# A change to a kernel

A Trainium2 kernel in raw Bass. Each change is traced through the code before it is run; then its result is given, and at the end why.

## The inputs

From the reference program:

~~~python
D_MODEL = 1024
BATCH = 1
SEQ = 512
DEPTH = 2
HEAD_DIM = 64
PLE_DIM = 256
GRID_W = 64
ROPE_THETA = 10000.0
RMS_EPS = 1e-6
D_FF = 2816
A_HEADS = 12
A_KV_HEADS = 4
A_GROUP = A_HEADS // A_KV_HEADS
A_RADIUS = 128
B_PAIRS = ((128, 1), (512, 4), (2048, 16))
B_SLOTS = 4
B_HEADS = B_SLOTS * len(B_PAIRS)
C_HEADS = D_MODEL // HEAD_DIM
NA_KH = 8
NA_KW = 16
A_Q = A_HEADS * HEAD_DIM
A_KV = A_KV_HEADS * HEAD_DIM
B_W = B_HEADS * HEAD_DIM
AB_IN = A_Q + 2 * A_KV + 3 * B_W
AB_OUT = A_Q + B_SLOTS * HEAD_DIM
C_IN = 3 * C_HEADS * HEAD_DIM
C_OUT = C_HEADS * HEAD_DIM
N_EVEN = (DEPTH + 1) // 2
N_ODD = DEPTH // 2
NEG_INF = -1e30
DEPTH_2 = 1
EPS = 1e-6
D_MIX = D_MODEL
HG_HEADS = 4
HG_DK = 128
HG_DV = 128
HG_WIDTH = HG_HEADS * HG_DV
HG_CHUNK = 64
NSA_HEADS = 8
NSA_KV_GROUPS = 2
NSA_HD = 64
NSA_WIDTH = NSA_HEADS * NSA_HD
NSA_KV = NSA_KV_GROUPS * NSA_HD
CMP_BLOCK = 32
CMP_STRIDE = 16
CMP_HIDDEN = 256
SEL_BLOCK = 64
N_SEL = 16
WINDOW = 512
Q_BLOCK = 128
TOP_K = 8
def setup_inputs(seed=0):
    out = dict(first_inputs(seed))
    for name, value in second_inputs(seed + 1).items():
        if name != "x":
            out[name + "_2"] = value
    return out
def setup_inputs(seed=0):
    import zlib
    import numpy as np
    out = dict(_drawn_inputs(seed))
    spreads = {}
    factors = {'sink_a': 56.32,
     'norm1_g_2': 2.969,
     'hg_norm_g_2': 16.467,
     'cmp_pos_k_2': 8.0,
     'cmp_b1_k_2': 60.97,
     'cmp_pos_v_2': 14.085,
     'cmp_b1_v_2': 64.0,
     'final_g_2': 7.93,
     'norm2_g_2': 4.7,
     'router_bias_2': 3.366}
    for name, (base, spread) in spreads.items():
        noise = np.random.default_rng([zlib.crc32(name.encode()), seed]).standard_normal(out[name].shape)
        drawn = base * np.exp(spread * noise) if base else spread * noise
        out[name] = __import__('jax').numpy.asarray(drawn.astype(out[name].dtype))
    for name, factor in factors.items():
        out[name] = (out[name] * factor).astype(out[name].dtype)
    return out
~~~

## The kernel

This version passes the check below. Parts that the changes do not touch are left out, as marked.

~~~python
from contextlib import ExitStack, contextmanager
import numpy as np
import concourse.bass as bass
from concourse import mybir
ALU = mybir.AluOpType
ACT = mybir.ActivationFunctionType
AX = mybir.AxisListType
F32 = mybir.dt.float32
F32R = mybir.dt.float32r
I32 = mybir.dt.int32
P = 128
T = 512
TT = T // P
D = 1024
KD = D // P
# ... lines 16 to 22 left out
N_EXP = 64
EXP_H = 256
TOP_K = 8
MAX_BLOCKS = T * TOP_K // P + N_EXP
# ... lines 27 to 34 left out
NORMS = ["ffn1_0", "mix_0", "ffn2_0", "ple_0", "ffn1_1", "mix_1", "ffn2_1", "ple_1", "first", "norm1", "norm2", "final"]
# ... lines 36 to 44 left out
for _l in range(2):
    PHASES += [(f"gu_{_l}_0", 2 * NF), (f"down_{_l}_0", KD * len(DOWN))]
    PHASES += [("in_ab", 20), ("v_ab", 8), ("out_ab", 8)] if _l == 0 else [("in_c", 16), ("v_c", 8), ("out_c", 8)]
    PHASES += [(f"gu_{_l}_1", 2 * NF), (f"down_{_l}_1", KD * len(DOWN)), (f"pg_{_l}", 8), (f"pp_{_l}", 2)]
PHASES += [("in_2", 20), ("tok_2", 8), ("cmp", 8), ("out_2", 8), ("shared", 6)]
WHOLE = ("cmp", "shared")
BASE, CUT = {}, {}
_at = _cut = 0
for _name, _n in PHASES:
    assert _n % 2 == 0
# ... lines 55 to 61 stand in the diff
for _l in range(2):
    for _k in range(2):
        STAGE_PHASES[f"ffn{_k + 1}_{_l}"] = [f"gu_{_l}_{_k}", f"down_{_l}_{_k}"]
    STAGE_PHASES[f"ple_{_l}"] = [f"pg_{_l}", f"pp_{_l}"]
class Chain:
    def __init__(self, eng, sem):
        self.eng, self.sem, self.n, self.turn = eng, sem, 0, None
    def __call__(self, ins):
        ins.then_inc(self.sem, 1)
        self.n += 1
        self.eng.wait_ge(self.sem, self.n if self.turn is None else self.turn + self.n)
# ... lines 73 to 84 left out
def block_kernel(nc, dr, out, stop_at=None):
    with ExitStack() as ctx:
# ... lines 87 to 99 left out
        with ExitStack() as overlay:
            hid_buf = overlay.enter_context(nc.sbuf_tensor("hid", [P, 2 * NF * T], F32R))
# ... lines 102 to 108 left out
        mask = sb("mask", 3072)
# ... lines 110 to 121 left out
        mod = sb("mod", 64)
        ps_t = ctx.enter_context(nc.psum_tensor("ps", [P, 8 * T], F32))
        h, xn, mixed = tiles(h_buf[:, :], T), tiles(xn_buf[:, :], T), tiles(mixed_buf[:, :], T)
        x_hi, x_lo = tiles(x_hi_buf[:, :], T), tiles(x_lo_buf[:, :], T)
        stage, w_hi, w_lo = ([b[:, s * UNIT:(s + 1) * UNIT] for s in range(2)] for b in (stage_buf, w_hi_buf, w_lo_buf))
        hid_hi, hid_lo = tiles(hid_buf[:, 0:NF * T], T), tiles(hid_buf[:, NF * T:2 * NF * T], T)
        p_buf, p_hi, p_lo = big[:, 8 * T:10 * T], hid_buf[:, 10 * T:12 * T], hid_buf[:, 12 * T:14 * T]
        sq, sil, tmp = tiles(sq_buf[:, :], T), tiles(sil_buf[:, :], T), tiles(tmp_buf[:, :], T)
# ... lines 130 to 138 stand in the diff
            a, n = COLS[name]
            return cols[:, a:a + n]
        consts_in = sem("consts_in")
# ... lines 142 to 153 left out
        xn_ready = sem("xn_ready")
        x_hi_ready = sem("x_hi_ready")
# ... lines 156 to 165 left out
        NORM_N = {n: k for k, n in enumerate(NORMS)}
# ... lines 167 to 175 left out
        def plan_a():
            q, kk = tiles(big[:, 0:12 * T], T), tiles(big[:, 12 * T:20 * T], T)
            v = tiles(big[:, 20 * T:20 * T + 4 * D], D)
            units = []
# ... lines 180 to 193 left out
        def plan_b():
            q, kk = tiles(big[:, 0:12 * T], T), tiles(big[:, 12 * T:20 * T], T)
            v = tiles(big[:, 20 * T:20 * T + 4 * D], D)
            units = []
# ... lines 198 to 214 left out
        def plan_c():
            q, kk = tiles(big[:, 0:8 * T], T), tiles(big[:, 8 * T:16 * T], T)
            v = tiles(big[:, 16 * T:16 * T + 4 * D], D)
            units = []
# ... lines 219 to 239 left out
        def plan_n():
# ... lines 241 to 243 left out
            units = []
# ... lines 245 to 260 left out
        for name, units, sc_banks, pt_banks in (("a", plan_a(), (0, 1, 2), (3, 4)), ("b", plan_b(), (0,), (3,)),
                                                ("c", plan_c(), (0, 1, 2), (3, 4)), ("n", plan_n(), (0,), (3,))):
            ATT[name] = dict(
                units=units, sc=sc_banks, pt=pt_banks,
# ... lines 265 to 290 left out
        tab = {n: sem(f"tab_{n}") for n in (
# ... lines 292 to 297 left out
        raw_upper = [sem(f"raw_upper{j}") for j in range(3)]
        raw_parted = [sem(f"raw_parted{j}") for j in range(3)]
# ... lines 300 to 312 left out
        RAW = 2048
        raw = [big[:, 12288:14336], big[:, 14336:16384], xn_buf[:, 0:RAW]]
        raw_hi = [hid_buf[:, 2 * j * RAW:(2 * j + 1) * RAW] for j in range(3)]
        raw_lo = [hid_buf[:, (2 * j + 1) * RAW:(2 * j + 2) * RAW] for j in range(3)]
# ... lines 317 to 327 left out
        before, iota_t = mask[:, 0:P], mask[:, P:P + T]
        iota_e2 = mask[:, 640:704]
        slot_no, tok_no = mask[:, 704:705], mask[:, 705:709]
        tab_sb = mask[:, 1024:1024 + 2 * MAX_BLOCKS + 8].rearrange("p (b c) -> p b c", c=2)
        tab_f = mask[:, 1280:1280 + MAX_BLOCKS + 4]
# ... lines 333 to 367 left out
        def _(sp):
            sp.dma_start(h_buf[:, :], dr["xT"]).then_inc(consts_in, 16)
# ... lines 370 to 372 left out
            def first_two(phase):
                base, cut = BASE[phase][0], CUT[phase]
                for s in range(2):
                    if phase == "out_2":
                        sp.wait_ge(units_done, base + s - 1)
                    elif base:
                        sp.wait_ge(parted, cut + s - 1)
                    load(phase, 0, s)
            def others(phase):
                (base, n), cut = BASE[phase], CUT[phase]
                if n > 2:
                    with sp.Fori(1, n // 2) as i:
                        for s in range(2):
                            if phase in WHOLE:
                                sp.wait_ge(units_done, i * 2 + (base + s - 1))
                            else:
                                sp.wait_ge(parted, i * 2 + (cut + s - 1))
                            load(phase, i, s)
            def stream(phase):
                first_two(phase)
                others(phase)
            def load_ada(m, first):
                if not first:
                    sp.wait_ge(ada["used"], m + 1 - ADA_S)
                sp.dma_start(ada_w[m % ADA_S], dr["ada"][m, :, :]).then_inc(ada_in[m % ADA_S], 16)
# ... lines 398 to 405 left out
            def att_mask(name, ap, n, after=None):
                if after is not None:
                    sp.wait_ge(*after)
                sp.dma_start(mask[:, 0:n], dr[ap]).then_inc(ATT[name]["mask_in"], 16)
            for st in STAGES:
# ... lines 411 to 414 left out
                elif st.startswith("ple"):
                    l = st[-1]
                    sp.wait_ge(h_ready, NORM_H[f"ple_{l}"])
                    sp.dma_start(p_buf, dr["pT"][int(l), :, :]).then_inc(p_in, 16)
                    stream(f"pg_{l}")
                    stream(f"pp_{l}")
                elif st == "mix_0":
                    att_mask("a", "mask_ab", 2560)
                    stream("in_ab")
                    stream("v_ab")
                    first_two("out_ab")
                    sp.wait_ge(units_done, u("v_ab") + 8)
                    for m in ADA_UNITS[st]:
                        load_ada(m, m < ADA_S)
                    others("out_ab")
                elif st == "mix_1":
                    att_mask("c", "mask_c", 64, (h_ready, H_AT["mix_0"]))
                    stream("in_c")
                    stream("v_c")
                    first_two("out_c")
                    sp.wait_ge(units_done, u("v_c") + 8)
                    for hd in range(16):
                        if hd >= 2:
                            sp.wait_ge(ATT["c"]["sc_read"], TT * (hd - 1))
                        b = 64 + 1024 * (hd % 2)
# ... lines 440 to 447 stand in the diff
                    stream("tok_2")
                    sp.wait_ge(h_ready, H_AT["mix_1"])
                    sp.dma_start(mask[:, 0:1024], dr["mask_h"]).then_inc(hg["mask_in"], 16)
                    stream("cmp")
# ... lines 452 to 468 stand in the diff
                    turns = sp.value_load(n_turns[0:1, 0:1], min_val=1, max_val=MAX_BLOCKS // 2)
                    def load_raw(e, j):
                        src = dr["exp_dn" if j == 2 else "exp_gu"][bass.ds(e, 1), :, :].rearrange("a p n -> p (a n)")
                        sp.dma_start(raw[j], src if j == 2 else src[:, j * RAW:(j + 1) * RAW]).then_inc(raw_in[j], 16)
                    def expert_of(b):
                        return sp.value_load(dr["block_e"][0:1, b], min_val=0, max_val=N_EXP - 1)
                    sp.wait_ge(tab["tok_out"], 16)
                    sp.wait_ge(units_done, u("shared") + 4)
# ... lines 477 to 482 stand in the diff
                    with sp.Fori(0, turns) as i:
                        for s in range(2):
                            e1, e2 = expert_of(bass.ds(i * 2 + (s + 1), 1)), expert_of(bass.ds(i * 2 + (s + 2), 1))
                            for j in range(2):
                                sp.wait_ge(raw_parted[j], i * 2 + (s + 2) if j == 0 else i * 4 + (2 * s + 4))
                                load_raw(e2, j)
                            sp.wait_ge(raw_parted[2], i * 2 + (s + 1))
                            load_raw(e1, 2)
            if stop_at is None:
                sp.wait_ge(xn_ready, KD * len(NORMS))
# ... lines 493 to 498 left out
        def _(pe):
# ... lines 500 to 524 left out
            def dense(phase, operand):
                for s in range(2):
                    unit_waits(phase, 0, s)
                    wh, wl = tiles(w_hi[s], P), tiles(w_lo[s], P)
                    for k in range(KD):
                        if s == 0:
                            pe.wait_ge(x_hi_ready, PART_AT[operand] + k + 1)
                        nc.tensor.matmul(ps[:, s, :], wh[:, k, :], x_hi[:, k, :], start=(k == 0), stop=False)
                        nc.tensor.matmul(ps[:, s, :], wl[:, k, :], x_hi[:, k, :], start=False, stop=False)
                for s in range(2):
                    for k in range(KD):
                        if s == 0:
                            pe.wait_ge(x_ready, PART_AT[operand] + k + 1)
# ... lines 538 to 548 left out
            def token_major(phase):
                U, units = BASE[phase]
# ... lines 551 to 567 left out
            def ffn(st):
# ... lines 569 to 572 left out
                U = u(phase)
# ... lines 574 to 586 left out
            def attention(name):
                a = ATT[name]
                units, ns, np_ = a["units"], len(a["sc"]), len(a["pt"])
# ... lines 590 to 665 left out
            def compress():
                U = u("cmp")
# ... lines 668 to 690 left out
                                o, a, b = ps[0:N_CMP, 5, g * HD:g * HD + HD], hb[:, j, g * 31:g * 31 + 31], w2[:, j, :]
                            last = nc.tensor.matmul(o, a, b, start=(j == 0), stop=(j == 1))
                    last.then_inc(cm["kv"], 1)
# ... lines 694 to 699 stand in the diff
            def token_major_tokens():
                for t in range(TT):
                    if t >= 2:
                        pe.wait_ge(tab["tok_sb"], t - 1)
                    for k in range(KD):
                        last = nc.tensor.transpose(ps[:, 2 * (t % 2) + k // 4, (k % 4) * P:(k % 4) * P + P],
                                                   xn[:, k, t * P:t * P + P], eye[:, :])
                    last.then_inc(tab["tok_ps"], 1)
            def ranks():
                pe.wait_ge(tab["sel"], 1)
                pe.wait_ge(tab["const_in"], 16)
# ... lines 711 to 718 left out
                last.then_inc(tab["rank"], 1)
            def turn_tokens(s, n):
                pe.wait_ge(gathered[s], n[0])
                if n[1] is not None:
# ... lines 723 to 726 left out
            def gate_up(s, n):
                pe.wait_ge(bk["xt"], n + 1)
                for j in range(2):
                    pe.wait_ge(raw_parted[j], n + 1 if j == 0 else 2 * n + 2)
# ... lines 731 to 747 left out
            def routed():
                pe.wait_ge(tab["ready"], 1)
                turns_n = pe.value_load(n_turns[0:1, 0:1], min_val=1, max_val=MAX_BLOCKS // 2)
# ... lines 751 to 755 left out
                with pe.Fori(0, turns_n) as i:
                    for s in range(2):
# ... lines 758 to 764 left out
                        pe.wait_ge(raw_parted[2], i * 2 + (s + 1))
                        pe.wait_ge(bk["ol"], i * 2 + (s + 1))
                        wh, wl = tiles(raw_hi[2], D), tiles(raw_lo[2], D)
                        for n in range(2):
                            for j in range(2):
                                c = slice(n * T, (n + 1) * T)
                                last = three(ps[:, 4 + n, :], hid_t_hi[s][:, j, :], hid_t_lo[s][:, j, :],
                                             wh[:, j, c], wl[:, j, c], j == 0, j == 1)
                        last.then_inc(bk["dn"], 1)
# ... lines 774 to 781 stand in the diff
                    for k in range(KD):
                        last = nc.tensor.matmul(ps[:, j, :], w[:, k, :], xn[:, k, :], start=(k == 0), stop=(k == KD - 1))
                    last.then_inc(units_done, 1)
            def expert_dn(w, m, n, hbuf):
                if n is not None:
# ... lines 787 to 791 left out
            for st in STAGES:
                if st.startswith("ffn"):
                    ffn(st)
                elif st.startswith("ple"):
# ... lines 796 to 799 left out
                    U = u(f"pp_{l}")
# ... lines 801 to 810 left out
                elif st == "mix_0":
# ... lines 812 to 818 left out
                    dense("out_ab", "out_ab")
                elif st == "mix_1":
# ... lines 821 to 824 left out
                    for g in range(ADA_G, ADA // 4):
                        ada_group(g)
                    dense("out_c", "out_c")
                elif st == "mix_2":
                    norm_sum("first")
                    norm_sum("norm1")
                    dense("in_2", "norm1")
                    token_major("tok_2")
                    compress()
                    hgrn()
                    attention("n")
# ... lines 836 to 849 stand in the diff
                        pe.wait_ge(loaded[j], 16 * ((U + 4 + j) // 2 + 1))
                        for m in range(4):
# ... lines 852 to 857 left out
        def _(act):
            link = Chain(act, act_own)
            act.dma_start(cols[:, :], dr["cols"]).then_inc(consts_in, 16)
            act.dma_start(rot[:, :], dr["rot"]).then_inc(consts_in, 16)
            act.dma_start(eye[:, :], dr["eye"]).then_inc(consts_in, 16)
            act.wait_ge(consts_in, 64)
            act.wait_ge(set_up, 1)
            def upper(phase, turn, step, j, n=UNIT):
                U = BASE[phase][0] + j
# ... lines 867 to 873 left out
            def squares(name, ready, n):
                for k in range(KD):
                    if ready is not None:
                        act.wait_ge(ready, n + k + 1)
# ... lines 878 to 880 left out
            def norm(name, part=True, shift=None):
                if name in TILEWISE:
                    act.wait_ge(sq_used, TILE_N[name] + KD)
                else:
                    act.wait_ge(sum_ready, SUM_N[name] + 1)
                nc.scalar.activation(std[:, :], ps[:, SUM_BANK[name], :], ACT.Sqrt, bias=eps[:, 0:1], scale=1.0 / D
                                     ).then_inc(std_ready, 1)
                if part:
                    for k in range(KD):
                        operand(k, xn_ready, KD * NORM_N[name] + k + 1, shift=shift)
            def operand(k, *ready, shift=None):
                act.wait_ge(*ready)
# ... lines 893 to 896 left out
                ins.then_inc(x_hi_ready, 1)
            def ffn(st):
                norm(st)
                l, k = st[-1], int(st[3]) - 1
                U = u(f"gu_{l}_{k}")
# ... lines 902 to 911 left out
            def attention(name):
                a = ATT[name]
                units, np_ = a["units"], len(a["pt"])
                for i in range(len(units) + 2):
                    if i < len(units):
# ... lines 917 to 920 left out
                        if un["sink"] is not None:
                            nc.scalar.activation(es[:, b:b + 1], negm[:, 4 * b:4 * b + 1], ACT.Exp,
                                                 bias=col("sink")[:, un["sink"]:un["sink"] + 1])
# ... lines 924 to 983 left out
            for st in STAGES:
# ... lines 985 to 999 left out
                elif st == "mix_0":
                    nc.scalar.activation(mod[:, 56:64], col("c"), ACT.Silu).then_inc(ada["c"], 1)
# ... lines 1002 to 1010 left out
                elif st == "mix_1":
# ... lines 1012 to 1015 left out
                    act.wait_ge(ada["used"], ADA)
                    for k in range(KD):
                        operand(k, ATT["c"]["out"], k + 1)
                    weights("out_c")
                elif st == "mix_2":
                    squares("first", h_ready, H_AT["ple_1"] - KD)
                    norm("first", part=False)
                    squares("norm1", xn_ready, KD * NORM_N["first"])
                    norm("norm1", shift=mod[:, 0:8])
# ... lines 1025 to 1036 left out
                        operand(k, *((hg["o_out"], k + 1) if k < 4 else (ATT["n"]["out"], k - 3)))
                    for j in range(2):
                        upper("out_2", 0, 2, j)
# ... lines 1040 to 1045 stand in the diff
                        act.wait_ge(tab["tok_ps"], t + 1)
                        nc.scalar.activation(tok[:, t, :], ps_t[:, 2 * (t % 2) * T:2 * (t % 2) * T + D], ACT.Copy
                                             ).then_inc(tab["tok_sb"], 1)
                    U = u("shared")
                    act.wait_ge(units_done, U + 4)
# ... lines 1051 to 1057 stand in the diff
                        if used is not None:
                            act.wait_ge(*used)
                        nc.scalar.activation(raw_hi[j], raw[j], ACT.Copy).then_inc(raw_upper[j], 1)
                    def tokens(s, n, used):
                        act.wait_ge(bk["tx"], n)
                        if used is not None:
# ... lines 1064 to 1068 left out
                    for j in range(3):
                        raw_part(j, 0)
                    tokens(0, 1, None)
                    tokens(1, 2, None)
                    raw_part(0, 1, (bk["gua"], 1))
                    silu(0, 2)
                    raw_part(1, 1, (bk["gu"], 2))
                    with act.Fori(0, turns_n) as i:
                        for s in range(2):
# ... lines 1078 to 1080 left out
                            raw_part(0, n + 2, (bk["gua"], n + 2))
# ... lines 1082 to 1092 left out
        def _(pool):
# ... lines 1094 to 1104 left out
            def ada_unit(m):
                pool.wait_ge(ada_in[m % ADA_S], 16 * (m // ADA_S + 1))
                o = ada_acc[m // 4 % len(ada_acc)]
                for j in range(2):
                    k = 2 * (m % 4) + j
                    w = ada_w[m % ADA_S][:, j * T:(j + 1) * T]
                    link(nc.gpsimd.tensor_scalar(o if k == 0 else w, w, mod[:, 56 + k:57 + k], None, ALU.mult))
                    if k > 0:
                        link(nc.gpsimd.tensor_tensor(o, o, w, ALU.add))
                pool.sem_inc(ada["used"], 1)
            def bias_mask(hd):
# ... lines 1116 to 1119 left out
                b = mask[:, a:a + 1024].rearrange("p (a n) -> p a n", n=64)
                last = nc.gpsimd.tensor_tensor(b, b, mask[:, None, 0:64].to_broadcast([P, 16, 64]), ALU.add)
# ... lines 1122 to 1133 left out
            for st in STAGES:
                if st == "mix_1":
                    weights("in_c")
                    weights("v_c")
# ... lines 1138 to 1145 stand in the diff
                elif st == "mix_2":
                    weights("in_2")
                    weights("tok_2")
                    hgrn()
                    for j in range(2):
                        lower("out_2", 0, 2, j)
                    weights("out_2")
                elif st != "moe":
                    for phase in STAGE_PHASES[st]:
                        if phase == "out_ab":
                            pool.wait_ge(ada["c"], 1)
                            for m in ADA_UNITS[st]:
                                ada_unit(m)
                        weights(phase)
                else:
                    pool.wait_ge(tab["pairs"], 1)
                    pool.wait_ge(tab["clear"], 16)
                    for n in range(TT * TOP_K):
                        nc.gpsimd.indirect_dma_start(
                            out=dr["table"], out_offset=bass.IndirectOffsetOnAxis(ap=place[:, n:n + 1], axis=0),
                            in_=pay[:, 2 * n:2 * n + 2], in_offset=None).then_inc(tab["filled"], 16)
                    pool.wait_ge(tab["ready"], 1)
                    turns_n = pool.value_load(n_turns[0:1, 0:1], min_val=1, max_val=MAX_BLOCKS // 2)
                    pool.wait_ge(tab["tok_out"], 16)
                    def gather(s, b, n):
                        nc.gpsimd.tensor_copy(idx[:, s:s + 1], tab_sb[:, b, 0].bitcast(I32)).then_inc(bk["staged"], 1)
# ... lines 1172 to 1176 left out
                    def raw_part(j, n):
                        c = slice(RAW // 2 if j == 1 else 0, RAW)
                        pool.wait_ge(raw_upper[j], n + 1)
                        nc.gpsimd.tensor_tensor(raw_lo[j][:, c], raw[j][:, c], raw_hi[j][:, c].bitcast(F32), ALU.subtract
                                                ).then_inc(raw_parted[j], 1)
                    pool.wait_ge(units_done, u("shared") + 4)
                    for s in range(2):
                        gather(s, slice(s, s + 1), s + 1)
                    raw_part(1, 0)
                    raw_part(2, 0)
                    pool.wait_ge(bk["tx"], 1)
                    gather(0, slice(2, 3), 3)
                    raw_part(1, 1)
                    with pool.Fori(0, turns_n) as i:
                        for s in range(2):
                            pool.wait_ge(bk["tx"], i * 2 + (s + 2))
                            gather(1 - s, bass.ds(i * 2 + (s + 3), 1), i * 2 + (s + 4))
                            raw_part(1, i * 2 + (s + 2))
                            raw_part(2, i * 2 + (s + 1))
                    pool.wait_ge(gathered[0], turns_n * 16 + 32)
        @block.vector
        def _(dve):
# ... lines 1199 to 1201 left out
            dve.sem_inc(evac_done, 2)
            def clear_squares():
                link(nc.vector.memset(acc[:, :], 0.0))
# ... lines 1205 to 1223 stand in the diff
                    hi = x_hi[:, k, :].bitcast(F32)
                    if shift is None:
                        ins = nc.vector.tensor_tensor(x_lo[:, k, :], mixed[:, k, :], hi, ALU.subtract)
                    else:
                        ins = nc.vector.scalar_tensor_tensor(out=x_lo[:, k, :], in0=mixed[:, k, :], scalar=shift[:, k:k + 1],
                                                             in1=hi, op0=ALU.add, op1=ALU.subtract)
                    ins.then_inc(x_ready, 1)
            def residual(phase, name, factor, per=1, bank=0):
                U, n = BASE[phase]
                clear_squares()
                with link.loop(KD // 2, 4) as i:
                    for s in range(2):
# ... lines 1236 to 1239 left out
                        nc.vector.scalar_tensor_tensor(out=hm, in0=ps[:, bank + s, :], scalar=f, in1=hm,
                                                       op0=ALU.mult, op1=ALU.add).then_inc(h_ready, 1)
# ... lines 1242 to 1245 left out
            def modulation(g0, g1):
                dve.wait_ge(ada["ps"], g1)
                c = slice(4 * g0, 4 * g1)
                nc.vector.tensor_tensor(mod[:, c], ps[:, 5, c], col("b_ada")[:, c], ALU.add).then_inc(ada["read"], 1)
            def ffn(st):
# ... lines 1251 to 1254 left out
                with link.loop(NF, 0) as i:
# ... lines 1256 to 1259 left out
                    nc.vector.tensor_tensor(hid_buf[:, bass.ds(i * T + NF * T, T)], tmp[:, 0, :],
                                            hid_buf[:, bass.ds(i * T, T)].bitcast(F32), ALU.subtract).then_inc(hid_ready, 1)
# ... lines 1262 to 1271 left out
            def rope_units(phase, first, n, dst, scale):
                U = u(phase) + first
# ... lines 1274 to 1278 left out
            def copy_units(phase, first, n, dst, scale=1.0):
                U = u(phase) + first
# ... lines 1281 to 1284 left out
            def token_units(phase, first, n, dst, pitch, width=256):
                U = u(phase)
# ... lines 1287 to 1293 left out
            def attention(name):
                a = ATT[name]
                units, ns = a["units"], len(a["sc"])
# ... lines 1297 to 1367 left out
            def compress():
                U = u("cmp")
# ... lines 1370 to 1391 left out
            def hgrn_gates():
# ... lines 1393 to 1398 left out
                nc.vector.tensor_tensor(lbs[:, 4:8], lg[:, 4:8], m, ALU.subtract).then_inc(hg["lbe"], 1)
# ... lines 1400 to 1420 left out
            def hgrn():
                q, f = tiles(big[:, R_HQ:R_HF], T), tiles(big[:, R_HF:R_HG], T)
                dve.wait_ge(hg["mask_in"], 16)
                def diff(i):
# ... lines 1425 to 1429 left out
                    nc.vector.tensor_tensor(hg_e[i % 4].rearrange("p (n c) -> p n c", c=2 * half), bv,
                                            bv[:, :, half - 1:half].to_broadcast([P, T // (2 * half), 2 * half]),
                                            ALU.subtract).then_inc(hg["diff"], 1)
# ... lines 1433 to 1486 left out
            def router():
# ... lines 1488 to 1532 left out
                nc.vector.tensor_scalar(s_buf[:, 2560:2816], s_buf[:, 768:1024], IMM, None, ALU.is_equal).then_inc(tab["sel"], 1)
            def tables():
# ... lines 1535 to 1538 left out
                nc.vector.memset(empty, 0.0).then_inc(tab["zero"], 1)
                dve.wait_ge(tab["const_in"], 16)
                dve.wait_ge(tab["rank"], 1)
# ... lines 1542 to 1555 left out
                link(nc.vector.scalar_tensor_tensor(out=pos, in0=pos, scalar=float(MAX_BLOCKS + 4), in1=blk,
                                                    op0=ALU.mult, op1=ALU.add))
                p3 = tiles(pos, N_EXP)
                link(nc.vector.tensor_tensor(p3, p3, begin[:, None, :].to_broadcast([P, TT, N_EXP]), ALU.add))
                for t in range(TT):
                    ins = nc.vector.tensor_tensor_scan(nth[:, t, :], ones[:, 0:N_EXP], sel[:, t, :], 0.0, ALU.mult, ALU.add)
                link(ins)
                link(nc.vector.tensor_tensor(nth, nth, sel, ALU.mult))
                for t in range(TT):
                    for k in range(TOP_K):
                        n = t * TOP_K + k
                        for c, (src, dst) in enumerate(((p3, posk[:, n:n + 1]), (wr, pay3[:, n, 1:2]))):
                            ins = nc.vector.scalar_tensor_tensor(out=terms[:, 2 * k + c, :], in0=nth[:, t, :], scalar=float(k + 1), in1=src[:, t, :],
                                                                 op0=ALU.is_equal, op1=ALU.mult, accum_out=dst)
                    link(ins)
                    link(nc.vector.tensor_copy(pay3[:, t * TOP_K:(t + 1) * TOP_K, 0].bitcast(I32),
                                               tok_no[:, t:t + 1].to_broadcast([P, TOP_K])))
                nc.vector.tensor_copy(place, posk).then_inc(tab["pairs"], 1)
# ... lines 1574 to 1576 left out
                link(nc.vector.scalar_tensor_tensor(out=blk[:, 0:N_EXP], in0=iota_e2, scalar=end[:, N_EXP - 1:N_EXP],
                                                    in1=ones[:, 0:N_EXP], op0=ALU.is_lt, op1=ALU.mult, accum_out=nt))
                link(nc.vector.tensor_scalar(be, be, float(N_EXP - 1), None, ALU.min))
# ... lines 1580 to 1605 stand in the diff
                                            ).then_inc(bk["xt"], 1)
                def add_sent(i):
                    for m in range(KD):
# ... lines 1609 to 1616 stand in the diff
                hidden(0, slice(0, 1), 1)
                raw_part(1, 1)
                with dve.Fori(0, turns_n) as i:
                    for s in range(2):
                        n = i * 2 + s
                        dve.wait_ge(bk["hth"], n + 1)
                        nc.vector.tensor_tensor(hid_t_lo[s], tiles(ps[:, 3, 0:EXP_H], P), hid_t_hi[s].bitcast(F32),
                                                ALU.subtract).then_inc(bk["hts"], 1)
                        raw_part(0, n + 2)
                        hidden(1 - s, bass.ds(i * 2 + (s + 1), 1), i * 2 + (s + 2))
                        tokens(s, n + 3)
                        raw_part(1, n + 2)
                        if s == 0:
                            add_sent(i)
                        nc.vector.tensor_scalar(send[:, s * T:(s + 1) * T], iota_t, tab_f[:, bass.ds(i * 2 + s, 1)], None,
                                                ALU.is_equal)
                        dve.wait_ge(bk["oh"], i * 2 + (s + 1))
                        nc.vector.tensor_tensor(o_lo[:, s * D:(s + 1) * D], ps_t[:, 4 * T:4 * T + D],
                                                o_hi[:, s * D:(s + 1) * D].bitcast(F32), ALU.subtract).then_inc(bk["ol"], 1)
                add_sent(turns_n)
                dve.wait_ge(bk["added"], turns_n * KD + (KD + 2))
            def expert_add(m, n, first):
# ... lines 1639 to 1642 left out
                else:
                    nc.vector.tensor_tensor(y, y, ps[:, 4 + m % 4, :], ALU.add).then_inc(moe["acc"], 1)
            for st in STAGES:
                if st.startswith("ffn"):
                    ffn(st)
                elif st.startswith("ple"):
# ... lines 1649 to 1652 left out
                    nc.vector.tensor_tensor(p_lo, p_buf, p_hi.bitcast(F32), ALU.subtract).then_inc(p_parted, 1)
                    g = tiles(big[:, 0:8 * T], T)
                    U = u(f"pp_{l}")
                    dve.wait_ge(evac_done, U + 2)
                    for s in range(2):
                        dve.wait_ge(units_done, U + s + 1)
                        for m in range(4):
                            k = 4 * s + m
                            link(nc.vector.tensor_tensor(g[:, k, :], g[:, k, :], ps[:, k, :], ALU.mult))
                            nc.vector.tensor_tensor(h[:, k, :], h[:, k, :], g[:, k, :], ALU.add).then_inc(h_ready, 1)
# ... lines 1663 to 1689 left out
                elif st == "mix_2":
# ... lines 1691 to 1696 left out
                    dve.wait_ge(xn_ready, KD * (NORM_N["first"] + 1))
                    dve.sem_inc(h_ready, KD)
                    norm("norm1", mixed)
                    operand("norm1", shift=mod[:, 0:8])
                    copy_units("in_2", 0, 4, R_HQ, HG_SCALE)
                    copy_units("in_2", 4, 8, R_HF)
                    U = u("in_2") + 12
# ... lines 1704 to 1720 left out
                    link(nc.vector.tensor_scalar(g3[:, :, 0], g3[:, :, 0], mask[:, 640:641], None, ALU.mult))
                    dve.sem_inc(ATT["n"]["qkv"], 1)
                    attention("n")
# ... lines 1724 to 1730 stand in the diff
                    hb = tiles(s_buf[:, 1536:2560], T)
                    for j in range(2):
# ... lines 1733 to 1737 left out
                    for m in range(KD):
                        nc.vector.scalar_tensor_tensor(out=h[:, m, :], in0=mixed[:, m, :], scalar=mod[:, 40 + m:41 + m],
                                                       in1=h[:, m, :], op0=ALU.mult, op1=ALU.add).then_inc(h_ready, 1)
                    norm("final", mixed)
# ... lines 1742 to 1844 left out
def _program(nc, arrays, stop_at=None):
    dr = {n: nc.dram_tensor(f"in_{n}", a.shape, F32, kind="ExternalInput").ap() for n, a in arrays.items()}
    dr["tok"] = nc.dram_tensor("tokens", [T, D], F32, kind="Internal").ap()
    dr["table"] = nc.dram_tensor("slots", [P * (MAX_BLOCKS + 4), 2], F32, kind="Internal").ap()
    dr["block_e"] = nc.dram_tensor("block_experts", [1, P], I32, kind="Internal").ap()
# ... lines 1850 to 1860 left out
~~~

## The check

Each version is built for the chip and then run in the instruction-level simulator with its race detector on. The run must end, and the outputs must be finite and agree with the reference within bounds. A version can fail by a data race, a semaphore race, a deadlock, NaN or inf, wrong values, a read of memory that it has not written, or a refusal by the build. The simulator fills memory that was never written with NaN and refuses most reads of bytes that still belong to an earlier tile.

## Change 1, to the kernel above

~~~diff
--- before.py
+++ after.py
@@ -55,7 +55,8 @@
     BASE[_name], CUT[_name] = (_at, _n), _cut
     _at += _n
     _cut += 0 if _name in WHOLE else _n
-PARTS = ["ffn1_0", "mix_0", "out_ab", "ffn2_0", "ple_0", "ffn1_1", "mix_1", "out_c", "ffn2_1", "ple_1", "norm1", "out_2"]
+PARTS = ["ffn1_0", "mix_0", "out_ab", "ffn2_0", "ple_0", "ffn1_1", "mix_1", "out_c", "ffn2_1", "ple_1", "norm1", "out_2",
+         "norm2"]
 PART_AT = {n: KD * k for k, n in enumerate(PARTS)}
 STAGE_PHASES = {"mix_0": ["in_ab", "v_ab", "out_ab"], "mix_1": ["in_c", "v_c", "out_c"],
                 "mix_2": ["in_2", "tok_2", "cmp", "out_2"], "moe": ["shared"]}
@@ -130,9 +131,8 @@
         ps = tiles(ps_t[:, :], T)
         ada_w = [xn_buf[:, s * UNIT:(s + 1) * UNIT] for s in range(4)]
         ADA, ADA_S = 48, len(ada_w)
-        ADA_UNITS = {"mix_0": range(0, 28), "mix_1": range(28, ADA)}
+        ADA_UNITS = {"mix_0": range(0, 32), "mix_1": range(32, ADA)}
         ADA_G = len(ADA_UNITS["mix_0"]) // 4
-        ADA_HEADS = [[28 + 2 * hd, 29 + 2 * hd] if hd < 4 else [32 + hd] for hd in range(16)]
         ada_acc = [b[:, j, :] for b in (sq, sil, tmp) for j in range(2)] + [std[:, :], rstd[:, :]]
         cos, sin = rot[:, 0:T], rot[:, T:2 * T]
         def col(name):
@@ -440,8 +440,7 @@
                         for r in range(2):
                             sp.dma_start(mask[64 * r:64 * r + 64, b + 64 * r:b + 64 * r + 960],
                                          dr["rpb"][hd, :, :]).then_inc(c_bias_in[hd % 2], 16)
-                        for m in ADA_HEADS[hd]:
-                            load_ada(m, False)
+                        load_ada(ADA_UNITS[st][hd], False)
                     others("out_c")
                 elif st == "mix_2":
                     stream("in_2")
@@ -452,17 +451,15 @@
                     att_mask("n", "mask_n", 641, (hg["o_out"], 4))
                     stream("out_2")
                 elif st == "moe":
-                    stream("shared")
+                    first_two("shared")
                     sp.wait_ge(h_ready, H_AT["mix_2"])
                     sp.dma_start(mask[:, 0:709], dr["mask_m"]).then_inc(tab["const_in"], 16)
+                    others("shared")
                     sp.wait_ge(tab["tok_sb"], TT)
                     sp.dma_start(dr["tok"].rearrange("(t p) n -> p t n", p=P), tok).then_inc(tab["tok_out"], 16)
                     sp.wait_ge(tab["zero"], 1)
                     sp.dma_start(dr["table"].rearrange("(p b) c -> p (b c)", p=P), empty
                                  ).then_inc(tab["clear"], 16)
-                    sp.wait_ge(tab["filled"], 16 * TT * TOP_K)
-                    sp.dma_start(mask[:, 1024:1024 + 2 * MAX_BLOCKS + 8], dr["table"].rearrange("(p b) c -> p (b c)", p=P)
-                                 ).then_inc(tab["in"], 16)
                     sp.wait_ge(tab["blocks"], 1)
                     sp.dma_start(dr["block_e"].rearrange("a p -> p a"), block_e).then_inc(tab["blocks_out"], 16)
                     sp.wait_ge(tab["blocks_out"], 16)
@@ -477,6 +474,9 @@
                     first, second = expert_of(slice(0, 1)), expert_of(slice(1, 2))
                     for j in range(3):
                         load_raw(first, j)
+                    sp.wait_ge(tab["filled"], 16 * TT * TOP_K)
+                    sp.dma_start(mask[:, 1024:1024 + 2 * MAX_BLOCKS + 8], dr["table"].rearrange("(p b) c -> p (b c)", p=P)
+                                 ).then_inc(tab["in"], 16)
                     for j in range(2):
                         sp.wait_ge(raw_parted[j], j + 1)
                         load_raw(second, j)
@@ -694,6 +694,8 @@
             def router():
                 for t in range(TT):
                     for k in range(KD):
+                        if t == 0:
+                            pe.wait_ge(x_hi_ready, PART_AT["norm2"] + k + 1)
                         last = nc.tensor.matmul(ps[:, 4, t * N_EXP:(t + 1) * N_EXP], xn[:, k, t * P:t * P + P],
                                                 tiles(col("router_w"), N_EXP)[:, k, :], start=(k == 0), stop=(k == KD - 1))
                 last.then_inc(rt["lg"], 1)
@@ -774,8 +776,8 @@
                         if s == 0:
                             send_two(i)
                 send_two(turns_n)
-            def expert_gu(U):
-                for j in range(4):
+            def expert_gu(U, units):
+                for j in units:
                     s = j % 2
                     pe.wait_ge(loaded[s], 16 * ((U + j) // 2 + 1))
                     w = tiles(stage[s], P)
@@ -836,14 +838,14 @@
                     dense("out_2", "out_2")
                 elif st == "moe":
                     norm_sum("norm2")
-                    pe.wait_ge(xn_ready, KD * (NORM_N["norm2"] + 1))
                     router()
                     token_major_tokens()
                     U = u("shared")
                     pe.wait_ge(evac_done, U + 2)
                     pe.wait_ge(tab["tok_sb"], TT)
-                    expert_gu(U)
+                    expert_gu(U, range(1))
                     ranks()
+                    expert_gu(U, range(1, 4))
                     hb = tiles(s_buf[:, 1536:2560], T)
                     pe.wait_ge(moe["hid"], 1)
                     for j in range(2):
@@ -1040,6 +1042,10 @@
                     weights("out_2")
                 elif st == "moe":
                     norm("norm2", part=False)
+                    for k in range(KD):
+                        act.wait_ge(xn_ready, KD * NORM_N["norm2"] + k + 1)
+                        nc.scalar.activation(xn[:, k, :], xn[:, k, :], ACT.Identity, bias=mod[:, 24 + k:25 + k]
+                                             ).then_inc(x_hi_ready, 1)
                     act.wait_ge(rt["lg"], 1)
                     nc.scalar.activation(s_buf[:, 0:256], ps[:, 4, 0:256], ACT.Sigmoid).then_inc(rt["sig"], 1)
                     for t in range(TT):
@@ -1051,7 +1057,7 @@
                     for j in range(2):
                         last = nc.scalar.activation(sil[:, j, :], ps[:, j, :], ACT.Silu)
                     last.then_inc(moe["sil"], 1)
-                    act.wait_ge(tab["ready"], 1)
+                    act.wait_ge(tab["blocks"], 1)
                     turns_n = act.value_load(n_turns[0:1, 0:1], min_val=1, max_val=MAX_BLOCKS // 2)
                     def raw_part(j, n, used=None):
                         act.wait_ge(raw_in[j], n * 16 + 16)
@@ -1138,8 +1144,7 @@
                     bias_mask(0)
                     bias_mask(1)
                     for hd in range(16):
-                        for m in ADA_HEADS[hd]:
-                            ada_unit(m)
+                        ada_unit(ADA_UNITS[st][hd])
                         if hd + 2 < 16:
                             bias_mask(hd + 2)
                     weights("out_c")
@@ -1205,19 +1210,14 @@
             def add_square(hm):
                 link(nc.vector.tensor_tensor(sq[:, 0, :], hm, hm, ALU.mult))
                 link(nc.vector.tensor_tensor(acc[:, :], acc[:, :], sq[:, 0, :], ALU.add))
-            def norm(name, dst, shift=None):
+            def norm(name, dst):
                 gain = col(f"g_{name}")
                 dve.wait_ge(std_ready, NORM_N[name] + 1)
                 link(nc.vector.reciprocal(rstd[:, :], std[:, :]))
                 for k in range(KD):
                     ins = nc.vector.scalar_tensor_tensor(out=dst[:, k, :], in0=h[:, k, :], scalar=gain[:, k:k + 1],
                                                          in1=rstd[:, :], op0=ALU.mult, op1=ALU.mult)
-                    if shift is None:
-                        ins.then_inc(xn_ready, 1)
-                    else:
-                        link(ins)
-                        nc.vector.tensor_scalar(dst[:, k, :], dst[:, k, :], shift[:, k:k + 1], None, ALU.add
-                                                ).then_inc(xn_ready, 1)
+                    ins.then_inc(xn_ready, 1)
             def operand(name, shift=None):
                 for k in range(KD):
                     dve.wait_ge(x_hi_ready, PART_AT[name] + k + 1)
@@ -1580,26 +1580,27 @@
                 nc.vector.tensor_copy(block_e, be)
                 nc.vector.tensor_copy(n_turns, nt).then_inc(tab["blocks"], 1)
             def routed():
-                dve.wait_ge(tab["in"], 16)
-                link(nc.vector.tensor_copy(tab_f, tab_sb[:, :, 0].bitcast(I32)))
-                dve.wait_ge(tab["filled"], 16 * TT * TOP_K)
+                def raw_part(j, n):
+                    dve.wait_ge(raw_upper[j], n + 1)
+                    c = slice(0, RAW // 2 if j == 1 else RAW)
+                    nc.vector.tensor_tensor(raw_lo[j][:, c], raw[j][:, c], raw_hi[j][:, c].bitcast(F32), ALU.subtract
+                                            ).then_inc(raw_parted[j], 1)
                 dve.wait_ge(moe["acc"], KD)
                 nc.vector.memset(o_hi[:, :].bitcast(F32), 0.0)
                 nc.vector.memset(o_lo[:, :].bitcast(F32), 0.0)
                 link(nc.vector.memset(send[:, :].bitcast(F32), 0.0))
                 dve.sem_inc(bk["ol"], 1)
                 dve.sem_inc(bk["added"], 2)
+                raw_part(0, 0)
+                raw_part(1, 0)
+                dve.wait_ge(tab["in"], 16)
+                link(nc.vector.tensor_copy(tab_f, tab_sb[:, :, 0].bitcast(I32)))
                 dve.sem_inc(tab["ready"], 1)
                 turns_n = dve.value_load(n_turns[0:1, 0:1], min_val=1, max_val=MAX_BLOCKS // 2)
                 def hidden(s, b, n):
                     dve.wait_ge(bk["sil"], n)
                     nc.vector.scalar_tensor_tensor(out=hid_b[s], in0=sil_b[s], scalar=tab_sb[:, b, 1],
                                                    in1=ps[:, 2, EXP_H:2 * EXP_H], op0=ALU.mult, op1=ALU.mult).then_inc(bk["hid"], 1)
-                def raw_part(j, n):
-                    dve.wait_ge(raw_upper[j], n + 1)
-                    c = slice(0, RAW // 2 if j == 1 else RAW)
-                    nc.vector.tensor_tensor(raw_lo[j][:, c], raw[j][:, c], raw_hi[j][:, c].bitcast(F32), ALU.subtract
-                                            ).then_inc(raw_parted[j], 1)
                 def tokens(s, n):
                     dve.wait_ge(bk["xh"], n)
                     nc.vector.tensor_tensor(xgt_lo[s], tiles(ps_t[:, 0:D], P), xgt_hi[s].bitcast(F32), ALU.subtract
@@ -1609,8 +1610,6 @@
                         dve.wait_ge(bk["sum"], i * KD + (m + 1))
                         nc.vector.tensor_tensor(mixed[:, m, :], mixed[:, m, :], ps[:, 6 + m % 2, :], ALU.add
                                                 ).then_inc(bk["added"], 1)
-                raw_part(0, 0)
-                raw_part(1, 0)
                 tokens(0, 1)
                 tokens(1, 2)
                 raw_part(0, 1)
@@ -1724,7 +1723,7 @@
                     operand("out_2")
                     residual("out_2", st, mod[:, 16:24])
                 elif st == "moe":
-                    norm("norm2", xn, shift=mod[:, 24:32])
+                    norm("norm2", xn)
                     router()
                     tables()
                     dve.wait_ge(moe["sil"], 1)
~~~

### Trace

**1. Hunks, in order.**
- PARTS gains "norm2"; `PART_AT["norm2"]` = 96.
- `ADA_UNITS` splits 32/16 and `ADA_G` goes 7 to 8. `ADA_HEADS` is removed from the SP and Pool loops.
- SP "moe": the `mask_m` load moves between `first_two("shared")` and `others("shared")`. The table read back into `mask[:, 1024:1224]` moves behind the first three `load_raw`.
- PE: the router waits `x_hi_ready`; `expert_gu` takes a unit range; `ranks()` runs after unit 0.
- ACT: eight in-place Identity activations add `mod[:, 24+k]` to `xn`; `tab["ready"]` becomes `tab["blocks"]`.
- DVE: `norm` loses its shift; `routed` puts memsets and two `raw_part` before `tab["in"]` and drops the `filled` wait.

**2. x_hi_ready count.** There were 12 parts of 8, so 96 increments precede the stage. ACT adds one per k, and PE at t=0 waits for 97, 98, up to 104. These are the last increments by stage order and ACT queue order. The missing `x_ready` increments for "norm2" matter only if something waits for them; no printed line does.

**3. xn in place.** DVE writes `xn[:, k, :]` and increments `xn_ready`. ACT waits `KD * NORM_N["norm2"] + k + 1`, writes in place, then increments. PE reads tile k after that increment. For t=1..3 all tiles have been waited for. Transposes and gate matmuls follow on PE. The removed PE wait on `xn_ready` is implied through ACT. Does DVE read or rewrite `xn` here? The final norm writes `mixed`, so no. Identity with a `[P,1]` fp32 bias at scale 1 computes `x + bias`, the old value.

**4. Who writes mod[:, 24:32]?** `modulation(g0, g1)` writes columns `4*g0:4*g1`. With ADA_G = 8, columns 0:32 come from mix_0 and 32:48 from mix_1. ACT's `xn_ready` wait follows that DVE write by whole stages, with many linked DVE waits between. The exact calls are left out, but the range form covers both halves if they use `ADA_G`.

**5. Accumulators.** `ada_acc` has 8 entries: sq, sil and tmp (two each), std, rstd. In mix_0, groups 0..7 now reach index 7, `rstd`. Could DVE still need `rstd` from the mix_0 norm? SP loads ada weights after `units_done >= u("v_ab") + 8`, and PE could only run v_ab after the normalised operand existed, so those reads are over. The next writer is the reciprocal of ffn2_0, behind `std_ready`, behind PE's sum, after the ada groups in PE order. In the passing version, group 7 wrote `rstd` during attention c, through the same `attention` function. A use special to units a or b would be in lines left out.
In mix_1, groups 8..11 take sq0, sq1, sil0, sil1. The write of sq0 moves from head 2 to head 0. SP's loads there still follow `units_done >= u("v_c") + 8`. No printed reader of sq is active between those points.

**6. Load counts.** m=32 waits `ada["used"] >= 29`; mix_0 ends at 32. m=35 waits 32. m=36 waits 33, met once Pool finishes m=32, whose load is already issued. m=47 waits 44. `ADA_UNITS["mix_1"][hd]` covers 32..47 for hd 0..15. SP load m=36 precedes Pool's need of it. No cycle.

**7. Shared expert and ranks.** SP loads units 0 and 1, waits `h_ready` of mix_2, sends `mask_m`, then `others`: i=1 waits base+1 and base+2; i=2 waits base+3 and base+4. PE does unit 0, then `ranks()`, which waits `tab["sel"]` and `const_in`. The sel path is PE logits, ACT sigmoid, DVE router, with no need of unit 1. `const_in` is issued before SP waits for any new unit. Then units 1..3 run. No deadlock. The mask load moved earlier keeps its `h_ready` guard; attention n, the last user of mask, precedes out_2.
Which bank does `ranks` use? The lines are left out. In the old order it ran right after gate/up had filled banks 0..3 and without waiting for their readers, so a valid old version needs another bank. Writing 1..3 afterwards therefore does not damage the ranks.

**8. Deadlock around the table.** SP now runs: blocks, block_e out, `blocks_out`, turns, tok_out, `units_done` + 4, first experts, three raw loads, `filled`, table DMA, then `raw_parted` waits. ACT passes `tab["blocks"]` and does `raw_part(0..2, 0)` on `raw_in`. DVE's raw_part 0 and 1 wait `raw_upper`, both reachable without the table. Pool issues scatters after pairs and clear, so `filled` reaches 512. Then `in`, `ready`, PE and Pool proceed. ACT's `tokens(0, 1)` waits `bk["tx"]`, which needs only PE and gather. Pool's `raw_part(1, 0)` supplies the second increment that SP's `raw_parted[1] >= 2` wants; it is gated by `ready`, gated by `in`, issued before that wait. The cycle does not close.
Could DVE's increment for load 1 meet that `>= 2` instead of Pool's? `raw_part(1, 1)` needs `raw_upper[1] >= 2`, hence the second load, hence the wait itself. No.

**9. What did the old waits protect?** The scatters read `place` and `pay` until `filled`. Formerly raw loads, ACT's `raw_hi` writes and DVE's memsets of `o_hi`, `o_lo`, `send` all came after it. Now they may overlap. Do the buffers alias? Raw data goes to `big[12288:16384]` and `xn_buf[0:2048]`, `raw_hi`/`raw_lo` to `hid_buf[0:12288]`. The definitions of `place`, `pay`, `empty`, `o_hi`, `o_lo`, `send` are in lines left out. Other table temporaries are finished when `tab["blocks"]` fires. `tok` is covered for the raw loads by `tok_out`. The overlap with the pending scatters remains the one open exposure.

**10. Other early accesses.** xn as raw[2]: SP waits `units_done >= u("shared") + 4`, after PE's last read of `xn`. ACT's n_turns read follows `blocks`, which n_turns' own copy increments. `tab_f` and `tab_sb` are read by DVE after `in`; Pool reads `tab_sb` after `ready`. `raw_part` on DVE is defined before use. The memsets still follow `moe["acc"] >= KD` and precede `ready`; the `ol` and `added` increments keep their place. ACT's writes of `o_hi` need PE output that needs `ready`.

**11. Weighing.** Every printed count and order closes. The riskiest new access is the early raw preparation and memsets beside pending scatters; it is not closed by a printed line, only by `place` and `pay` lying elsewhere. For the in-place shift the closing line is `pe.wait_ge(x_hi_ready, PART_AT["norm2"] + k + 1)`. The forecast is a pass, with a data race on a hidden alias as the main alternative.

Verdict before the run: it passes the check (chance of passing: 75 in 100).

### Result

The version passed the check.

## Why change 1 passed

A near version deadlocked:

~~~text
DeadlockException: Deadlock detected!
simulate(): machine quiescent with 42 timeline(s) still parked — deadlock:
  core 0 I-10494: parked on SemWait { wait: SyncWait { sync_type: semaphore, id: 106, ant_name: Some("units_done"), wait_mode: sem_ge_imm, wait_value: Some(408), wait_reg: None }, receive_overhead_ns: 8 }
  core 0 I-11603: parked on SemWait { wait: SyncWait { sync_type: semaphore, id: 221, ant_name: Some("tab_pairs"), wait_mode: sem_ge_imm, wait_value: Some(1), wait_reg: None }, receive_overhead_ns: 8 }
[cut]
~~~

From that version to this one:

~~~diff
--- before.py
+++ after.py
@@ -452,7 +452,8 @@
                     stream("out_2")
                 elif st == "moe":
-                    stream("shared")
+                    first_two("shared")
                     sp.wait_ge(h_ready, H_AT["mix_2"])
                     sp.dma_start(mask[:, 0:709], dr["mask_m"]).then_inc(tab["const_in"], 16)
+                    others("shared")
                     sp.wait_ge(tab["tok_sb"], TT)
                     sp.dma_start(dr["tok"].rearrange("(t p) n -> p t n", p=P), tok).then_inc(tab["tok_out"], 16)
~~~

The easiest place to break was `ranks()`, which now sits between `expert_gu(U, range(1))` and `expert_gu(U, range(1, 4))` and waits `tab["const_in"]`. The code decides the case: an in-order queue must issue the load behind a wait before it waits for work that follows that wait. Here SP issues `mask_m` after `first_two("shared")`, before `others("shared")`. Its one guard, `h_ready`, belongs to the finished stage.

The near version ran the whole `stream("shared")` first. For i=1, s=1 SP needs `units_done` at base+2, but PE has finished only unit 0 (base+1) and stands in `ranks()`. The `mask_m` load behind SP's wait is never issued, so the cycle closes.

The message fits. Pool's `tab_pairs` wait is parked because DVE's `tables()` needs both `const_in` and `rank`. The `units_done` wait for 408 is likely ACT's `act.wait_ge(units_done, U + 4)`. The owner is not named, the base rests on left-out constants, and the SP and PE entries are not in the printed lines.

In the kernel before the change, `stream("shared")` was safe because `expert_gu(U)` finished all four units before `ranks()`. The later table read-back also closes, since no wait that SP meets before it, `filled` included, needs `tab["in"]` or `tab["ready"]`. Nothing was run on a chip.

The trace in hindsight. The forecast was right. Step 7 decided it: `const_in` is issued before SP waits for any unit beyond the first two loads, which is what the near version lacked. The recounts agree: 96 `x_hi_ready` increments before the stage, `ada["used"]` at 33 for m=36, base+1 to base+4 in `others`, and 512 for `filled`. Steps 4, 5, 7 and 9 rest in part on left-out lines: the `modulation` calls, users of `rstd`, the bank of `ranks`, and the places of `place`, `pay`, `o_hi` and `send`. The pass, with the race detector on, settles the aliasing doubt of step 9 for the simulated run only.

To carry over. When a wait is moved between units of a streamed phase, check that the queue which issues the awaited load does so before its own first wait on a unit that comes after the moved wait.
